# A change to a kernel

A Trainium2 kernel in raw Bass. Each change is traced through the code before it is run; then its result is given, and at the end why.

## The inputs

From the reference program:

~~~python
D_MODEL = 1024
BATCH = 1
SEQ = 512
DEPTH = 1
CHUNK = 64
Q_BLOCK = 128
PLE_DIM = 256
D_MIX = D_MODEL
D_ATTN = D_MIX // 2
D_CONV = D_MIX - D_ATTN
N_HEADS_A = 4
HEAD_DIM_V = D_ATTN // N_HEADS_A
HEAD_DIM_QK = HEAD_DIM_V // 2
CONV_WIDTH = 3
N_IN_PARTS = 8
D_IN = 4 * D_ATTN + 4 * D_CONV
EPS = 1e-6
SUBLN_EPS = 1e-5
N_META = 16
MLA_HEADS = 8
MLA_Q_RANK = 384
MLA_KV_RANK = 256
MLA_NOPE = 128
MLA_ROPE = 64
MLA_V = 128
ROPE_HALF = MLA_ROPE // 2
ROPE_THETA = 10000.0
GLA_HEADS = 4
GLA_DK = D_MODEL // 2
GLA_DV = D_MODEL
GLA_HK = GLA_DK // GLA_HEADS
GLA_HV = GLA_DV // GLA_HEADS
GLA_GATE_RANK = 16
GLA_TAU = 16.0
GLA_CHUNK = 16
PEER_HEADS = 8
PEER_NKEYS = 128
PEER_EXPERTS = PEER_NKEYS * PEER_NKEYS
PEER_QDIM = 256
PEER_HALF = PEER_QDIM // 2
PEER_TOPK = 16
PEER_BLOCK = 16
SPLITS = (MLA_Q_RANK, MLA_KV_RANK, MLA_ROPE, GLA_DK, GLA_DK, GLA_DV, GLA_GATE_RANK, GLA_DV, D_MODEL, D_MODEL)
_drawn_inputs = setup_inputs
def setup_inputs(seed=0):
    out = dict(first_inputs(seed))
    for name, value in second_inputs(seed + 1).items():
        if name != "x":
            out[name + "_2"] = value
    return out
def setup_inputs(seed=0):
    import zlib
    import numpy as np
    out = dict(_drawn_inputs(seed))
    spreads = {}
    factors = {'lambda_k1': 2.709,
     'lambda_q2': 2.903,
     'subln_gain': 3.712,
     'post_norm_gain': 2.822,
     'ple_norm_gain': 4.058,
     'norm_mix_2': 3.971,
     'mla_q_norm_2': 8.0,
     'mla_kv_norm_2': 8.0,
     'qn_nope_2': 8.0,
     'qn_pe_2': 8.0,
     'kn_nope_2': 8.0,
     'kn_pe_2': 8.0,
     'gla_b_a_2': 3.8,
     'gla_norm_2': 22.13,
     'norm_ffn_2': 25.768}
    for name, (base, spread) in spreads.items():
        noise = np.random.default_rng([zlib.crc32(name.encode()), seed]).standard_normal(out[name].shape)
        drawn = base * np.exp(spread * noise) if base else spread * noise
        out[name] = __import__('jax').numpy.asarray(drawn.astype(out[name].dtype))
    for name, factor in factors.items():
        out[name] = (out[name] * factor).astype(out[name].dtype)
    return out
~~~

## The kernel

This version passes the check below. Parts that the changes do not touch are left out, as marked.

~~~python
from contextlib import ExitStack
import numpy as np
import concourse.bass as bass
from concourse import mybir
F32 = mybir.dt.float32
BF16 = mybir.dt.bfloat16
F32R = mybir.dt.float32r
U32 = mybir.dt.uint32
ALU = mybir.AluOpType
ACT = mybir.ActivationFunctionType
AX_X = mybir.AxisListType.X
P = 128
D = 1024
KD = D // P
T = 512
TT = T // P
META = 16
TM = T + META
# ... lines 19 to 26 left out
ROPE = 64
SCALE_M = (128 + ROPE) ** -0.5
HG = 4
# ... lines 30 to 38 left out
HALF = 64
# ... lines 40 to 56 left out
for _name, _n in (("ident", P), ("ones", P), ("heads64", P), ("rot", P), ("iota", P), ("dist", T),
                  ("levels", 8 * P), ("reset", TM), ("cos", TM), ("sin", TM)):
# ... lines 59 to 61 left out
VEC = {}
_at = 0
for _name, _n in (("pre", 8), ("mix", 8), ("subln", 1), ("conv", 12), ("post", 8), ("ple", 8), ("qnorm", 3),
                  ("kvnorm", 2), ("qn", 1), ("kn", 1), ("qp", 1), ("kp", 1), ("ba", 4), ("gnorm", 2),
# ... lines 66 to 70 left out
WEIGHTS = ([(name, 8, 256, True) for name in FRONT]
           + [(f"wo{m}", 8, 256, True) for m in range(4)] + [("ple", 2, 1024, False)]
           + [(f"pg{m}", 8, 256, True) for m in range(4)]
# ... lines 74 to 80 stand in the diff
           + [(f"{g}{m}", 8, 256, True) for m in range(4) for g in ("tb", "ob")]
           + [(f"w2{m}", 8, 256, True) for m in range(4)] + [(f"pq{m}", 8, 256, True) for m in range(HP)])
WSLOT = 2048
PIECE = 512
NW = 4
NU = 2
WN = {w[0]: n for n, w in enumerate(WEIGHTS)}
WAT = {}
_at = 0
for _name, _k, _n, _ in WEIGHTS:
# ... lines 91 to 93 left out
UNITS_A = [(h, i) for h in range(HA) for i in range(TT)]
UNITS_M = [(h, i) for h in range(HM) for i in range(TT)]
# ... lines 96 to 107 stand in the diff
    jobs += [("S", 0), ("S", 1)]
    for u, (h, i) in enumerate(UNITS_A):
# ... lines 110 to 127 left out
    for n, name in enumerate(PARTS):
        jobs.append(({"qn": "uqn", "qp": "uqp", "kn": "kn"}[name[0:2]], int(name[2:])))
        if n == 0:
            jobs.append(("ss", "kpe"))
        if n >= 1:
            jobs.append(("ss", PARTS[n - 1]))
        if n == 1:
            jobs.append(("rot", "kpe"))
        if n >= 3 and PARTS[n - 3][0:2] == "qp":
            jobs.append(("rot", int(PARTS[n - 3][2:])))
# ... lines 138 to 140 left out
    for u, (h, i) in enumerate(UNITS_M):
# ... lines 142 to 145 left out
            jobs.append(("MS", u + 2))
        if u in SIDE_M:
# ... lines 148 to 154 stand in the diff
            jobs.append(("z", h + 1))
        jobs += [("lev", h, 4), ("lev", h, 5), ("oa", h), ("lev", h, 6), ("lev", h, 7), ("kd", h), ("st", h), ("go", h)]
    jobs.append(("gg", 0))
    jobs += [("ss", f"g{h}") for h in range(HG)]
    jobs += [("gg", h) for h in range(1, HG)]
# ... lines 160 to 188 left out
def build(nc, A):
    ctx = ExitStack()
    with ctx:
        def sb(name, shape, dt=F32):
            return ctx.enter_context(nc.sbuf_tensor(name, shape, dt))
        def sem(name):
            return ctx.enter_context(nc.semaphore(name))
# ... lines 196 to 199 left out
        wring, wparts = both("wring", [P, (NW + NU) * WSLOT])
# ... lines 201 to 210 left out
        def C(name, a=0, b=None):
            at, n = CONST[name]
            return cst[:, at + a:at + (n if b is None else b)]
        def V(name, i=0):
            at, _ = VEC[name]
            return vec[:, at + i:at + i + 1]
        def view(start, *dims):
            n = int(np.prod(dims))
            assert start + n <= AREA, (start, dims)
            flat = area[:, start:start + n]
            if len(dims) == 1:
                return flat
            if len(dims) == 2:
                return flat.rearrange("p (a b) -> p a b", a=dims[0])
            return flat.rearrange("p (a b c) -> p a b c", a=dims[0], b=dims[1])
        def blocks(start, width=T):
# ... lines 227 to 263 left out
        ckv = view(17024, 2, TM)
# ... lines 265 to 267 left out
        kp = sq_hi[:, 3 * TM:4 * TM]
        rot_tmp = view(19584, 1056)
        gq = sqbuf[:, 0:HG * T].rearrange("p (a b) -> p a b", a=HG)
        gk = view(21376, HG, TM)
        gv = view(15488, TT, 1024)
# ... lines 273 to 277 left out
        gaT = view(23488, TM)
# ... lines 279 to 291 left out
        at = 10240
# ... lines 293 to 315 left out
            flat2 = ap.bitcast(BF16).rearrange("p (z n) -> p z n", z=2)
            return [flat2[:, z, :].rearrange("p (a b) -> p a b", a=dims[0]) for z in range(2)]
# ... lines 318 to 327 stand in the diff
                 for i in range(2)]
        coef = [rt[:, :, :].rearrange("p a b -> p (a b)")[:, 0:2048].rearrange("p (j t) -> p j t", j=EG),
# ... lines 330 to 332 left out
        wa2_sb = C("dist")[0:16, :]
# ... lines 334 to 348 left out
        query_up = sem("query_up")
# ... lines 350 to 367 left out
        stats_ready = sem("stats_ready")
        exp_done = sem("exp_done")
# ... lines 370 to 375 stand in the diff
        cumulated = sem("cumulated")
# ... lines 377 to 422 left out
        def flat(key):
            return pair(key).rearrange("p a b -> p (a b)")
        def when_filled(eng, key):
            eng.wait_ge(filled[JOB[key] % NPAIR], JOB[key] // NPAIR + 1)
        def when_emptied(eng, key):
            eng.wait_ge(emptied[JOB[key] % NPAIR], JOB[key] // NPAIR + 1)
        def fills(ins, key):
            ins.then_inc(filled[JOB[key] % NPAIR], 1)
        def empties(ins, key):
            ins.then_inc(emptied[JOB[key] % NPAIR], 1)
        def slot(ring, index, name):
            _, k, n, _ = WEIGHTS[WN[name]]
# ... lines 435 to 444 left out
        def norm_sq(name):
            k = NORM[name]
            return sqbuf if NORMS[k][2] else small_sq[k % 2]
# ... lines 448 to 452 left out
        def _(sp):
            sp.dma_start(vec[:, :], A["vecs"]).then_inc(first_consts, 16)
            sp.dma_start(cst[:, 0:2 * P], A["consts"][:, 0:2 * P]).then_inc(first_consts, 16)
            for m in range(4):
                sp.dma_start(resid[:, 2 * m:2 * m + 2, 0:T], A["xT"][:, 2 * m:2 * m + 2, :]).then_inc(x_first[m], 16)
                part = slice(512 * m, 512 * m + 512)
                sp.dma_start(wring[:, part], A["weights"][:, part]).then_inc(w_first[m], 16)
            for g, (name, k, n, _) in enumerate(WEIGHTS):
# ... lines 461 to 463 left out
                if before == "pg3":
                    for m in range(4):
# ... lines 466 to 471 stand in the diff
                sp.dma_start(wring[:, at:at + k * n],
# ... lines 473 to 488 left out
            def load_u(g):
                if g >= 2:
                    sp.wait_ge(u_split, g - 1)
                sp.dma_start(u_raw[g % 2], A["uT"][g, :, :]).then_inc(u_in[g % 2], 16)
# ... lines 493 to 550 left out
        def _(pe):
# ... lines 552 to 558 left out
            def pieces(width):
                return ((0, 0, HALF_M), (HALF_M, HALF_M, HALF_M)) if width == TM else ((0, 0, T),)
            def project(key, name, tiles, src, k_tiles, width=T):
# ... lines 562 to 565 left out
                base = MF.start if width == TM else 0
                for a, m in enumerate(tiles):
                    for at, src_at, n in pieces(width):
                        c = base + a * 512 + at
                        for k in range(k_tiles):
                            mm = pe.matmul(out[:, c:c + n], w[:, k, m * P:(m + 1) * P],
                                           src[:, k, src_at:src_at + n], start=(k == 0), stop=(k == k_tiles - 1))
# ... lines 573 to 576 left out
            def three(out, a_parts, b_parts, first, last):
                (a_up, a_low), (b_up, b_low) = a_parts, b_parts
                pe.matmul(out, a_up, b_up, start=first, stop=False)
                pe.matmul(out, a_up, b_low, start=False, stop=False)
# ... lines 581 to 587 stand in the diff
                out = flat(key)
# ... lines 589 to 601 stand in the diff
                claim(key)
                up, low = split_arrived(f"{key[0]}{key[1]}")
                for m in range(2):
                    d = slice(m * P, (m + 1) * P)
                    for n, k in enumerate(order):
                        if (key[1] == 0 if first is None else first) and m == 0 and n % 2 == 0:
                            pe.wait_ge(pair_split, 4 * turn + n // 2 + 1)
                        mm = three(pair(key)[:, m, :], (up[:, k, d], low[:, k, d]),
                                   (parts[0][:, k, :], parts[1][:, k, :]), n == 0, n == KD - 1)
                fills(mm, key)
            def tokens_h(key, tiles):
                name = f"{key[0]}{key[1]}"
                claim(key)
                up, low = split_arrived(name)
                for a, t in enumerate(tiles):
                    n = P if t < TT else META
                    for k in range(KD):
                        mm = three(flat(key)[0:n, a * 256:a * 256 + 256], h_parts(k, t * P, n),
                                   (up[:, k, :], low[:, k, :]), k == 0, k == KD - 1)
                fills(mm, key)
            def tokens(key, name, tiles, src, k_tiles, col0, width):
# ... lines 623 to 627 left out
                for t in tiles:
                    n = P if t < TT else META
                    t0 = META + t * P if t < TT else 0
                    for c in range(0, width, 512):
                        for k in range(k_tiles):
                            mm = pe.matmul(out[0:n, at:at + 512], src[:, k, t0:t0 + n],
# ... lines 634 to 640 stand in the diff
                sq = norm_sq(name)
                out = flat(key)
                base = MF.start if width == TM else 0
                for a, starts in enumerate(groups):
# ... lines 645 to 651 stand in the diff
                key = ("ss", name)
                if pairs[0] == 0:
                    claim(key)
                sq = norm_sq(name)[:, 0:KD * width].rearrange("p (k t) -> p k t", k=KD)
                for m in pairs:
                    pe.wait_ge(squares, 4 * BIG.index(name) + m + 1)
                    for k in (2 * m, 2 * m + 1):
                        for at, n in ((0, T), (T, META)) if width == TM else ((0, T),):
                            mm = pe.matmul(flat(key)[:, at:at + n], ones, sq[:, k, at:at + n],
# ... lines 661 to 663 left out
            ident, ones, heads64 = C("ident"), C("ones"), C("heads64")
# ... lines 665 to 667 left out
            fills(pe.matmul(flat(("lam",))[:, 0:2], ones, small[:, 0:2], start=True, stop=True), ("lam",))
            def first_query(m):
# ... lines 670 to 677 left out
                up, low = W_parts("q0")
# ... lines 679 to 685 left out
            def first_key():
                key = ("k", 0)
                claim(key)
                up, low = split_arrived("k0")
# ... lines 690 to 695 left out
            def first_value():
                key = ("v", 0)
                claim(key)
                up, low = split_arrived("v0")
# ... lines 700 to 767 left out
            def mix_out(m, a, ks):
# ... lines 769 to 771 left out
                up, low = split_arrived(f"wo{m}")
# ... lines 773 to 801 left out
            def latent_query(c, pairs):
# ... lines 803 to 805 left out
                up, low = split_arrived(f"cq{c}")
                for m in pairs:
                    pe.wait_ge(gained_low, 4 + m + 1)
                    for k in (2 * m, 2 * m + 1):
                        for a in range(2 - c):
                            d = slice(a * P, (a + 1) * P)
                            mm = three(pair(key)[:, a, :], (up[:, k, d], low[:, k, d]),
# ... lines 813 to 815 left out
            big_sums("mix", TM, (0, 1, 2))
            latent_query(0, (0,))
# ... lines 818 to 834 stand in the diff
                if kind == "qn":
                    if m == 0:
                        pe.wait_ge(normed, NORM["cq"] + 1)
                    project(("uqn", m), f"uqn{m // 2}", (2 * (m % 2), 2 * (m % 2) + 1), cq, 3)
                elif kind == "qp":
                    project(("uqp", m), "uqp", (2 * m, 2 * m + 1), cq, 3)
                else:
                    if m == 0:
                        pe.wait_ge(normed, NORM["ckv"] + 1)
                    project(("kn", m), "ukv0", (m,), ckv, 2, TM)
            def sum_part(name):
                kind = name[0:2]
                if kind == "qn":
                    sums(name, ones, [[0], [T]])
                elif kind == "qp":
                    sums(name, heads64, [[0], [T]])
                else:
                    sums(name, ones, [[0]], TM)
# ... lines 853 to 859 stand in the diff
                    rotate_key()
                if n >= 3 and PARTS[n - 3][0:2] == "qp":
                    m = int(PARTS[n - 3][2:])
                    claim(("rot", m))
                    pe.wait_ge(normed, NORM[f"qp{m}"] + 1)
                    for a in range(2):
                        mm = pe.matmul(pair(("rot", m))[:, a, :], C("rot"), qp[:, 2 * m + a, :], start=True, stop=True)
                    fills(mm, ("rot", m))
            sum_part(PARTS[-1])
            for t in range(TT + 1):
                tokens(("mv", t), "ukv1", (t,), ckv, 2, 0, 1024)
            def scores_m(u):
                h, i = UNITS_M[u]
                key = ("MS", u)
                claim(key)
# ... lines 875 to 880 stand in the diff
                for at, n in ((0, HALF_M), (HALF_M, HALF_M)) if nk == TM else ((0, nk),):
                    pe.matmul(out[:, at:at + n], qn[:, h, i * P:(i + 1) * P], kn[:, h, at:at + n], start=True, stop=False)
                    mm = pe.matmul(out[:, at:at + n], qp[r:r + 64, h // 2, i * P:(i + 1) * P], kp[r:r + 64, at:at + n],
                                   start=False, stop=True)
                fills(mm, key)
            def side_m(key):
                g = key[0]
                if g == "gq":
# ... lines 889 to 898 stand in the diff
                when_emptied(pe, ("MT", TT * h + TT - 1))
# ... lines 900 to 903 left out
                fills(pe.matmul(flat(key)[:, 0:T], mvm[0:META, h * P:(h + 1) * P], mptm[0:META, :],
# ... lines 905 to 907 left out
            for u, (h, i) in enumerate(UNITS_M):
# ... lines 909 to 912 left out
                for b in range(i + 1):
                    pe.transpose(flat(("MT", u))[:, b * P:(b + 1) * P],
                                 mp[:, u % 3, META + b * P:META + (b + 1) * P], ident)
                fills(pe.transpose(flat(("MT", u))[0:META, 512:640], mp[:, u % 3, 0:META], ident), ("MT", u))
# ... lines 917 to 938 left out
            def gate_quarter(h, q):
# ... lines 940 to 943 left out
                up, low = split_arrived(f"ta{h}") if q == 0 else W_parts(f"ta{h}")
                d = slice(m * P, (m + 1) * P)
                for k in range(4 * (q % 2), 4 * (q % 2) + 4):
                    mm = three(pair(key)[:, m, :], (up[:, k, d], low[:, k, d]), h_parts(k, 0, T), k == 0, k == KD - 1)
                if q == 3:
                    fills(mm, key)
            def output_quarter(h, q):
# ... lines 951 to 955 left out
                for k in range(4 * (q % 2), 4 * (q % 2) + 4):
                    mm = pe.matmul(pair(key)[:, m, :], W(f"oa{h}")[:, k, m * P:(m + 1) * P], ya[:, k, :],
# ... lines 958 to 966 stand in the diff
                key = ("kd", h)
# ... lines 968 to 971 left out
                fills(pe.transpose(flat(key)[0:META, 512:640], kl[0][:, T:TM], ident), key)
            def inside_chunks(h):
# ... lines 974 to 976 left out
                for e in range(2):
                    for c in range(TT):
                        pe.matmul(pair(key)[:, e, c * P:(c + 1) * P], gv[:, c, h * HV + e * P:h * HV + (e + 1) * P],
# ... lines 980 to 1033 left out
            def raw_query(h, pairs):
# ... lines 1035 to 1037 left out
                up, low = split_arrived(f"pq{h}")
# ... lines 1039 to 1076 left out
            def pre(g):
                pe.wait_ge(u_split, g + 1)
                for j in range(EG):
                    if g:
                        pe.wait_ge(gelu_done, EG * (g - 1) + j + 1)
                    hidden(ps[:, j, :], u_hl[g % 2], j).then_inc(pre_done, 1)
# ... lines 1083 to 1134 left out
        def _(act):
# ... lines 1136 to 1140 left out
            def copy_out(key, dst, src, func=ACT.Copy, scale=1.0):
                when_filled(act, key)
                empties(act.activation(dst, src, func, scale=scale), key)
            def square(name, dst, src):
                k = NORM[name]
                back = 1 if (NORMS[k][2] or NORMS[k - 1][2]) else 2
                if k >= back:
                    when_filled(act, ("ss", NORMS[k - back][0]))
                act.activation(dst, src, ACT.Square).then_inc(squared, 1)
# ... lines 1150 to 1159 left out
            def square_two(name, m, src, width=T):
# ... lines 1161 to 1163 left out
                dst = sqbuf[:, 0:KD * width].rearrange("p (k t) -> p k t", k=KD)[:, 2 * m:2 * m + 2, :]
                act.activation(dst, src, ACT.Square).then_inc(squares, 1)
# ... lines 1166 to 1180 left out
            act.activation(W_parts("k0")[0], W("k0"), ACT.Copy).then_inc(part_rounded, 1)
# ... lines 1182 to 1184 left out
            def round_h(turn, name, width):
                for k in range(KD):
# ... lines 1187 to 1190 left out
                    act.activation(h_upper[:, k, 0:width], normed_x[:, k, 0:width], ACT.Copy).then_inc(h_rounded_k, 1)
# ... lines 1192 to 1213 left out
            def round_pair(n, parts, k, src):
                act.wait_ge(pair_made, n + 1)
                act.activation(parts[0][:, k:k + 2, :], src[:, k:k + 2, :], ACT.Copy).then_inc(pair_rounded, 1)
# ... lines 1217 to 1264 left out
            for m in range(4):
                when_filled(act, ("ple", m))
                square_two("ple", m, pair(("ple", m)))
                copy_out(("ple", m), eT[:, 2 * m:2 * m + 2, :], pair(("ple", m)))
# ... lines 1269 to 1271 left out
            for m in range(4):
                copy_out(("pg", m), sgT[:, 2 * m:2 * m + 2, :], pair(("pg", m)), ACT.Sigmoid)
# ... lines 1274 to 1279 left out
            when_filled(act, ("ss", "mix"))
            when_emptied(act, ("cq", 0))
# ... lines 1282 to 1295 stand in the diff
                key = part_job(name)
                sq = norm_sq(name)
                when_filled(act, key)
                if name[0:2] == "kn":
                    square(name, sq[:, 0:TM], flat(key)[:, MF])
                else:
                    square(name, sq[:, 0:1024].rearrange("p (a b) -> p a b", a=2), pair(key))
# ... lines 1303 to 1307 left out
            for t in range(TT + 1):
                if t < TT:
                    copy_out(("mv", t), mv[:, t, :], flat(("mv", t)))
                else:
                    copy_out(("mv", t), mvm[0:META, :], flat(("mv", t))[0:META, :])
# ... lines 1313 to 1323 left out
            def copy_gv(g, t):
                key = ("gv", g, t)
                cols = slice(256 * g, 256 * g + 256)
                if t < TT:
                    copy_out(key, gv[:, t, cols], flat(key)[:, 0:256])
                else:
                    copy_out(key, gvm[0:META, cols], flat(key)[0:META, 0:256])
            exps_m(0)
            exps_m(1)
            for u, (h, i) in enumerate(UNITS_M):
# ... lines 1334 to 1337 left out
                act.activation(mptm[0:META, i * P:(i + 1) * P], flat(key)[0:META, 512:640], ACT.Copy)
                empties(act.activation(mpt[:, i, 0:i + 1, :], flat(key)[:, 0:(i + 1) * P].rearrange(
                    "p (b t) -> p b t", b=i + 1), ACT.Copy), key)
                if u in SIDE_M:
                    key = SIDE_M[u]
                    g, m = key[0:2]
# ... lines 1344 to 1354 stand in the diff
            def decay_terms(h):
                key = ("z", h)
# ... lines 1357 to 1362 left out
                act.activation(la, flat(key)[:, 0:TM], ACT.Identity, bias=V("ba", h))
                empties(act.activation(b, flat(key)[:, 0:TM], ACT.Abs, bias=V("ba", h)), key)
                when_emptied(act, key)
# ... lines 1366 to 1372 stand in the diff
            for h in range(HG):
                b = bc[h % 2]
# ... lines 1375 to 1414 left out
            def sigmoid(m):
                if m < 2:
                    act.wait_ge(pair_made, 8 + HG)
# ... lines 1418 to 1441 left out
            act.activation(h_hl[0], hs, ACT.Copy).then_inc(h_rounded, 1)
            def query(h):
# ... lines 1444 to 1447 left out
                if HP - 4 <= h < HP - 2:
                    name = f"pq{h + 2}"
                    act.wait_ge(w_in[WN[name] % NW], 16 * (WN[name] // NW + 1))
                    act.activation(W_parts(name)[0], W(name), ACT.Copy).then_inc(query_up, 1)
            def round_u(g):
# ... lines 1453 to 1457 left out
                act.activation(u_hl[g % 2][0], u_raw3[g % 2], ACT.Copy).then_inc(u_rounded, 1)
# ... lines 1459 to 1481 left out
            def round_v(g):
# ... lines 1483 to 1485 left out
                act.activation(v_hl[g % 2][0], v_raw[g % 2], ACT.Copy).then_inc(v_rounded, 1)
            def round_coefs(g):
                for j in range(EG):
                    act.wait_ge(coef_mult, EG * g + j + 1)
                    act.activation(c_hl[g % 2][0][:, j, :], coef[g % 2][:, j, :], ACT.Copy).then_inc(coef_rounded, 1)
# ... lines 1491 to 1503 left out
            act.activation(w_hi, entT[:, 2, :], ACT.Copy).then_inc(gates_rounded, 1)
# ... lines 1505 to 1530 left out
        def _(dve):
# ... lines 1532 to 1536 left out
            def inverse(name, width):
                dve.wait_ge(rooted, NORM[name] + 1)
                return rt[:, NORM[name] % 2, 0:width]
            def scale_by(dst, src, gain, r, last=None):
                ins = dve.scalar_tensor_tensor(dst, src, gain, r, ALU.mult, ALU.mult)
                if last:
                    ins.then_inc(normed, 1)
# ... lines 1544 to 1570 left out
            def split_norm(turn, name, gain, width, between={}):
# ... lines 1572 to 1576 left out
                for k in range(KD):
                    ins = dve.scalar_tensor_tensor(normed_x[:, k, 0:width], resid[:, k, 0:width], V(gain, k), r,
# ... lines 1579 to 1590 left out
            def stats_a(u):
# ... lines 1592 to 1596 left out
                for m in range(2):
                    ins = dve.scalar_tensor_tensor(probs[:, u % 3, m, 0:nk], C("dist", T - nk, T), -SLOPES[h] / SCALE_A,
# ... lines 1599 to 1619 left out
            def conv_part(m):
                for a in (2 * m, 2 * m + 1):
                    dst = mixin[:, 4 + a, :]
# ... lines 1623 to 1693 left out
            def scale_latent(c):
                r = rt[:, NORM["mix"] % 2, 0:T]
                when_filled(dve, ("cq", c))
                if c == 0:
                    ins = dve.tensor_tensor(cq[:, 0:2, :], pair(("cq", 0)), r.unsqueeze(1).to_broadcast([P, 2, T]),
                                            ALU.mult)
                else:
                    ins = dve.tensor_tensor(cq[:, 2, :], flat(("cq", 1))[:, 0:T], r, ALU.mult)
                empties(ins, ("cq", c))
            split_norm(1, "mix", "mix", TM, {3: lambda: scale_latent(0), 6: lambda: scale_latent(1)})
            when_emptied(dve, ("cq", 1))
            r = inverse("cq", T)
            for k in range(3):
                scale_by(cq[:, k, :], cq[:, k, :], V("qnorm", k), r, k == 2)
# ... lines 1708 to 1714 stand in the diff
                when_filled(dve, key)
                empties(dve.tensor_tensor(tmp, turned, sin, ALU.mult), key)
                link(dve.tensor_tensor(dst, dst, cos, ALU.mult))
                when_emptied(dve, key)
                dve.tensor_tensor(dst, dst, tmp, ALU.add).then_inc(roped, 1)
            def part(name):
# ... lines 1721 to 1723 left out
                if kind == "kn":
                    return kn[:, m, :], flat(key)[:, MF], r[:, 0:TM]
                return ((qn if kind == "qn" else qp)[:, 2 * m:2 * m + 2, :], pair(key),
                        r[:, 0:1024].rearrange("p (a b) -> p a b", a=2))
            def copy_part(name):
                dst, src, _ = part(name)
# ... lines 1730 to 1736 stand in the diff
                dst, _, r = part(name)
                inverse(name, TM)
                when_emptied(dve, part_job(name))
                scale_by(dst, dst, V(name[0:2]), r, True)
                if n >= 2 and PARTS[n - 2][0:2] == "qp":
                    b = int(PARTS[n - 2][2:])
                    rope(b + 1, ("rot", b), qp[:, 2 * b:2 * b + 2, :], pair(("rot", b)),
                         C("cos", META, TM).unsqueeze(1).to_broadcast([P, 2, T]),
                         C("sin", META, TM).unsqueeze(1).to_broadcast([P, 2, T]),
                         rot_tmp[:, 0:1024].rearrange("p (a b) -> p a b", a=2))
            def stats_m(u):
# ... lines 1748 to 1752 left out
                link(dve.memset(unit_scores(u)[0:CHUNK, META + nk - CHUNK:META + nk], NEG))
# ... lines 1754 to 1790 left out
            def cumulate(h):
# ... lines 1792 to 1794 left out
                dve.tensor_tensor_scan(b, C("reset"), la, 0.0, ALU.mult, ALU.add).then_inc(cumulated, 1)
# ... lines 1796 to 1803 left out
            for h in range(HG):
                for n in range(1, 8):
# ... lines 1806 to 1811 left out
                    dve.tensor_tensor(kl[n % 2][:, 0:T], gk[:, h, 0:T], wl[n % 2], ALU.mult).then_inc(level_qk, 1)
# ... lines 1813 to 1816 left out
                    if n == 5:
                        dve.wait_ge(decays, h + 1)
                        dve.tensor_tensor(qb, qb, gq[:, h, :], ALU.mult).then_inc(qb_ready, 1)
# ... lines 1820 to 1828 left out
                dve.tensor_tensor(kl[0], kl[0], gk[:, h, :], ALU.mult).then_inc(kd_ready, 1)
# ... lines 1830 to 1840 left out
                for c in range(1, TT):
                    ins = dve.scalar_tensor_tensor(state[:, c, :], state[:, c - 1, :], dec[:, c - 1:c],
# ... lines 1843 to 1850 left out
            dve.wait_ge(normed, NORM[f"g{HG - 1}"] + 1)
# ... lines 1852 to 1881 left out
            for k in range(KD):
                ins = dve.scalar_tensor_tensor(hs[:, k, :], xs[:, k, :], V("ffn", k), r, ALU.mult, ALU.mult)
# ... lines 1884 to 1912 left out
            for h in range(HP):
# ... lines 1914 to 1921 left out
                for lo, hi, at, n in ((0, 4, 0, TOPK), (4, TOPK, CA, 4)):
                    ins = dve.tensor_tensor(cand[:, :, at:at + (hi - lo) * n].rearrange("p t (a b) -> p t a b", b=n),
# ... lines 1924 to 1928 left out
                ins = dve.tensor_tensor(ent[:, :, 2, heads], best, best[:, :, 0:1].to_broadcast([P, TT, TOPK]),
# ... lines 1930 to 1955 left out
            for t in range(TT):
                e3 = ent[:, t, 2, :].rearrange("p (h k) -> p h k", h=HP)
                ins = dve.tensor_tensor(e3, e3, bsum[:, t, :].unsqueeze(2).to_broadcast([P, HP, TOPK]), ALU.mult)
# ... lines 1959 to 1974 left out
            def add_quad(n):
# ... lines 1976 to 1978 left out
                dst = stage[:, piece % 2, :].rearrange("p (j t) -> p t j", t=HALF)
# ... lines 1980 to 1983 left out
            def split_u(g, piece):
# ... lines 1985 to 1988 left out
                ins = dve.tensor_tensor(u_hl[g % 2][1][:, k, :], u_raw3[g % 2][:, k, :], u_hl[g % 2][0][:, k, :],
# ... lines 1990 to 2035 left out
        def _(pool):
            pool.wait_ge(first_consts, 32)
            def split_group(i):
                name = SPLIT[i]
                g = WN[name]
                _, k, n, _ = WEIGHTS[g]
# ... lines 2042 to 2044 left out
                up, low = W_parts(name)
# ... lines 2046 to 2054 left out
                for d in parts:
                    ins = nc.gpsimd.tensor_tensor(low[:, d, :], W(name)[:, d, :], up[:, d, :], ALU.subtract)
                ins.then_inc(weights_split, 1)
            def lower_first(i):
                name = SPLIT[i]
                up, low = W_parts(name)
                for m in range(4):
# ... lines 2062 to 2068 left out
                    ins = nc.gpsimd.tensor_tensor(low[:, k, :], W(name)[:, k, :], up[:, k, :], ALU.subtract)
# ... lines 2070 to 2083 left out
            def split_u(g):
                pool.wait_ge(u_rounded, g + 1)
                for k in range(KD):
                    ins = nc.gpsimd.tensor_tensor(u_hl[g % 2][1][:, k, :], u_raw3[g % 2][:, k, :],
# ... lines 2088 to 2102 left out
def tables():
    c = np.zeros((P, NCONST), np.float32)
    def put(name, m):
        at, n = CONST[name]
# ... lines 2107 to 2111 left out
    rot = np.zeros((P, P), np.float32)
    for m in range(P):
        low = m % ROPE < ROPE // 2
# ... lines 2115 to 2118 left out
    at = T - P + r[:, None]
# ... lines 2120 to 2136 left out
def kernel(**inputs):
# ... lines 2138 to 2147 left out
        at, n = VEC[name]
# ... lines 2149 to 2164 left out
    put("lam", np.stack([x["lambda_q1"][0], x["lambda_q2"][0], x["lambda_k1"][0], x["lambda_k2"][0]], 1))
    put("eps", np.full((P, 1), EPS, f))
    put("subeps", np.full((P, 1), SUBLN_EPS, f))
    w1, w2 = x["w_in"][0], x["w_in_2"][0]
    part = {}
    def cut(name, m, width=256):
        for n in range(m.shape[1] // width):
            part[f"{name}{n}"] = m[:, n * width:(n + 1) * width]
    for n, g in enumerate(("q", "k", "v", "za", "b", "c", "u", "zc")):
        cut(g, w1[:, n * 512:(n + 1) * 512])
    at = 0
    two = {}
    for g, n in (("cq", 384), ("ckv", 256), ("kpe", 64), ("gq", 512), ("gk", 512), ("gv", 1024), ("ga", 16),
                 ("gg", 1024), ("ta", 1024), ("tb", 1024)):
        two[g] = w2[:, at:at + n]
# ... lines 2180 to 2187 stand in the diff
    part["uqp"] = uq[:, :, 128:192].reshape(384, 512)
    ukv = x["mla_w_ukv_2"][0].reshape(256, HM, 256)
    part["ukv0"], part["ukv1"] = ukv[:, :, 0:128].reshape(256, 1024), ukv[:, :, 128:256].reshape(256, 1024)
    part["ple"] = x["w_ple_proj"][0]
    for g, m in (("wo", x["w_out"][0]), ("pg", x["w_ple_gate"][0]), ("gq", two["gq"]), ("gv", two["gv"]),
                 ("gg", two["gg"]), ("ta", two["ta"]), ("tb", two["tb"]), ("oa", x["w_o_mla_2"][0]),
                 ("ob", x["w_o_gla_2"][0]), ("w2", x["w_out_2"][0]), ("pq", x["peer_w_q_2"][0])):
        cut(g, m)
    weights = np.concatenate([part[n].reshape(k, P, c).transpose(1, 0, 2).reshape(P, k * c) for n, k, c, _ in WEIGHTS],
# ... lines 2197 to 2199 left out
    arrays = {
        "xT": feature_major(x["x"][0]), "metaT": feature_major(x["meta_2"]), "pT": feature_major(x["p"][0, 0]),
        "consts": tables(), "vecs": vecs, "weights": np.ascontiguousarray(weights),
        "wa2": x["gla_w_a2_2"][0], "keysT": np.ascontiguousarray(x["peer_keys_2"][0].transpose(2, 0, 1)),
        "uT": np.ascontiguousarray(u.transpose(1, 4, 3, 2, 0)).reshape(GROUPS, P, KD * EG * P),
        "vT": np.ascontiguousarray(v.transpose(1, 0, 2, 3)).reshape(GROUPS, P, EG * D),
# ... lines 2206 to 2219 left out
~~~

## The check

Each version is built for the chip and then run in the instruction-level simulator with its race detector on. The run must end, and the outputs must be finite and agree with the reference within bounds. A version can fail by a data race, a semaphore race, a deadlock, NaN or inf, wrong values, a read of memory that it has not written, or a refusal by the build. The simulator fills memory that was never written with NaN and refuses most reads of bytes that still belong to an earlier tile.

## Change 1, to the kernel above

~~~diff
--- before.py
+++ after.py
@@ -74,7 +74,7 @@
            + [("cq0", 8, 256, True), ("cq1", 8, 128, True), ("ckv0", 8, 128, True), ("ckv1", 8, 128, True),
               ("kpe0", 8, 128, True), ("uqn0", 3, 512, False), ("uqn1", 3, 512, False), ("uqp", 3, 512, False),
               ("ukv0", 2, 1024, False), ("ukv1", 2, 1024, False), ("gq0", 8, 256, True), ("gq1", 8, 256, True)]
-           + [(f"gk{h}", 8, 128, True) for h in range(HG)] + [("ga0", 8, 16, True)]
+           + [(f"gk{h}", 8, 128, True) for h in range(HG)]
            + [(f"gv{g}", 8, 256, True) for g in range(4)]
            + [(f"{g}{m}", 8, 256, g == "ta") for m in range(4) for g in ("ta", "oa")]
            + [(f"gg{m}", 8, 256, True) for m in range(4)]
@@ -96,12 +96,13 @@
 SIDE_A = {u: (name[:-1], int(name[-1]))
           for u, name in zip((0, 1, 2, 3, 4, 5, 6, 7, 8, 9, 11, 13, 15), FRONT[3:])}
 PARTS = [f"qn{m}" for m in range(4)] + [f"qp{m}" for m in range(2)] + [f"kn{h}" for h in range(HM)]
-SIDES = ([("gq", m, a) for m in (0, 1) for a in (0, 1)] + [("gk", h) for h in range(HG)] + [("ga", 0)]
-         + [("gv", g, t) for g in range(3) for t in range(TT + 1)])
+SIDES = ([("gq", m, a) for m in (0, 1) for a in (0, 1)] + [("gk", h) for h in range(HG)]
+         + [("gv", g, t) for g in range(3) for t in range(TT + 1)] + [("gv", 3, 0)])
 SIDE_M = dict(zip([u for u in range(len(UNITS_M)) if UNITS_M[u][1]], SIDES))
 assert len(SIDE_M) == len(SIDES)
 HALF_M = TM // 2
 MF = slice(T - HALF_M, T + HALF_M)
+EARLY, LATE = slice(0, ROPE), slice(P - ROPE, P)
 def psum_jobs():
     jobs = [("lam",), ("ss", "n1")]
     jobs += [("q", 0), ("k", 0), ("turn",), ("v", 0)]
@@ -148,7 +149,7 @@
             jobs.append(SIDE_M[u])
     jobs.append(("MO", HM - 1))
     jobs.append(("z", 0))
-    jobs += [("gv", 3, t) for t in range(TT + 1)]
+    jobs += [("gv", 3, t) for t in range(1, TT + 1)]
     for h in range(HG):
         jobs += [("lev", h, 0), ("ta", h)] + [("lev", h, n) for n in (1, 2, 3)]
         if h + 1 < HG:
@@ -318,10 +319,10 @@
         h_hl = halves(sqbuf[:, 0:KD * T], KD)
         def split_halves(hi, lo, *dims):
             return [ap.bitcast(BF16).rearrange("p (a b) -> p a b", a=dims[0]) for ap in (hi, lo)]
-        u_raw = [wring[:, 4096:8192], view(16384, 4096)]
+        u_raw = [wring[:, 2048:6144], view(16384, 4096)]
         u_raw3 = [r.rearrange("p (k n) -> p k n", k=KD) for r in u_raw]
-        u_hl = [split_halves(wring[:, 8192:10240], wring[:, 0:2048], KD),
-                split_halves(wring[:, 10240:12288], wring[:, 2048:4096], KD)]
+        u_hl = [split_halves(wring[:, 10240:12288], wring[:, 6144:8192], KD),
+                split_halves(wring[:, 8192:10240], wring[:, 0:2048], KD)]
         v_raw = [view(0, EG, D), view(4096, EG, D)]
         v_hl = [halves(view(8192, 4096), EG), halves(view(12288, 4096), EG)]
         gslot = [ones_at[:, 2048 * i:2048 * i + 2048].rearrange("p (n j t) -> p n j t", n=PIECES, j=EG)
@@ -370,6 +371,7 @@
         probs_ready = sem("probs_ready")
         x2_ready = sem("x2_ready")
         roped = sem("roped")
+        kp_doubled = sem("kp_doubled")
         neg_max = sem("neg_max")
         mprobs = sem("mprobs")
         zbias = sem("zbias")
@@ -466,6 +468,9 @@
                         sp.wait_ge(x2_ready, m + 1)
                         sp.dma_start(A["x2"][:, 2 * m:2 * m + 2, :], resid[:, 2 * m:2 * m + 2, 0:T]
                                      ).then_inc(x2_stored, 16)
+                if name == "gq1":
+                    sp.wait_ge(roped, 1)
+                    sp.dma_start(kp[EARLY, :], kp[LATE, :]).then_inc(kp_doubled, 16)
                 if before:
                     when_filled(sp, last_job(before))
                 at = (g % NW) * WSLOT
@@ -581,7 +586,7 @@
                 return pe.matmul(out, a_low, b_up, start=False, stop=last)
             def h_parts(k, a, n):
                 return h_upper[:, k, a:a + n], h_lower[:, k, a:a + n]
-            def project_h(key, width=T, rows=P, ready=None, meta_first=False, tiles=None):
+            def project_h(key, width=T, ready=None, tiles=None):
                 name = f"{key[0]}{key[1]}"
                 claim(key)
                 up, low = split_arrived(name)
@@ -589,13 +594,13 @@
                 if tiles is None:
                     tiles = range(max(1, WEIGHTS[WN[name]][2] // P))
                 for m in tiles:
-                    for at, n in ((0, T), (T, META)) if width == TM else ((0, T),):
+                    for at, _, n in pieces(width):
                         for k in range(KD):
                             if ready is not None and m == 0 and at == 0:
                                 pe.wait_ge(h_ready, ready + k + 1)
-                            d = slice(m * P, m * P + rows)
-                            c = (T if at == 0 else T - META) if meta_first else (m - tiles[0]) * 512 + at
-                            mm = three(out[0:rows, c:c + n], (up[:, k, d], low[:, k, d]),
+                            d = slice(m * P, (m + 1) * P)
+                            c = (m - tiles[0]) * 512 + at + (MF.start if width == TM else 0)
+                            mm = three(out[:, c:c + n], (up[:, k, d], low[:, k, d]),
                                        h_parts(k, at, n), k == 0, k == KD - 1)
                 fills(mm, key)
             def project_parts(key, parts, turn, order=range(KD), first=None):
@@ -634,7 +639,7 @@
                                            w[:, k, col0 + c:col0 + c + 512], start=(k == 0), stop=(k == k_tiles - 1))
                         at += 512
                 fills(mm, key)
-            def sums(name, ones, groups, width=T):
+            def sums(name, ones, groups, width=T, rows=slice(0, P)):
                 key = ("ss", name)
                 claim(key)
                 pe.wait_ge(squared, squared_count(name))
@@ -645,7 +650,7 @@
                     for at, src_at, w in pieces(width):
                         o = base + a * 512 + at
                         for n, c in enumerate(starts):
-                            mm = pe.matmul(out[:, o:o + w], ones, sq[:, c + src_at:c + src_at + w],
+                            mm = pe.matmul(out[:, o:o + w], ones[rows, :], sq[rows, c + src_at:c + src_at + w],
                                            start=(n == 0), stop=(n == len(starts) - 1))
                 fills(mm, key)
             def big_sums(name, width=T, pairs=range(4)):
@@ -818,17 +823,18 @@
             big_sums("mix", TM, (3,))
             latent_query(0, (1, 2, 3))
             latent_query(1, range(4))
-            project_h(("ckv", 0), TM, ready=KD, meta_first=True)
+            project_h(("ckv", 0), TM, ready=KD)
             sums("cq", ones, [[0, T, 2 * T]])
-            project_h(("ckv", 1), TM, meta_first=True)
-            project_h(("kpe", 0), TM, meta_first=True)
+            project_h(("ckv", 1), TM)
+            project_h(("kpe", 0), TM)
             sums("ckv", ones, [[0, TM]], TM)
             def rotate_key():
                 claim(("rot", "kpe"))
                 pe.wait_ge(normed, NORM["kpe"] + 1)
                 rotated = flat(("rot", "kpe"))[:, MF]
                 for at in (0, HALF_M):
-                    mm = pe.matmul(rotated[:, at:at + HALF_M], C("rot"), kp[:, at:at + HALF_M], start=True, stop=True)
+                    mm = pe.matmul(rotated[:, at:at + HALF_M], C("rot")[LATE, :], kp[LATE, at:at + HALF_M],
+                                   start=True, stop=True)
                 fills(mm, ("rot", "kpe"))
             def project_part(name):
                 kind, m = name[0:2], int(name[2:])
@@ -853,7 +859,7 @@
             for n, name in enumerate(PARTS):
                 project_part(name)
                 if n == 0:
-                    sums("kpe", heads64, [[0]], TM)
+                    sums("kpe", heads64, [[0]], TM, LATE)
                 if n >= 1:
                     sum_part(PARTS[n - 1])
                 if n == 1:
@@ -875,6 +881,7 @@
                 if u == 0:
                     pe.wait_ge(normed, NORM["kn7"] + 1)
                     pe.wait_ge(roped, 3)
+                    pe.wait_ge(kp_doubled, 16)
                 r = 64 * (h % 2)
                 out = unit_scores(u)
                 nk = META + (i + 1) * P
@@ -889,10 +896,8 @@
                     project_h(key, tiles=(key[2],))
                 elif g == "gk":
                     project_h(key, TM)
-                elif g == "gv":
+                else:
                     tokens_h(key, (key[2],))
-                else:
-                    project_h(key, TM, rows=16)
             def outputs_m(h):
                 key = ("MO", h)
                 claim(key)
@@ -958,9 +963,9 @@
                                    start=(k == 0), stop=(k == KD - 1))
                 if q == 3:
                     fills(mm, key)
-            when_emptied(pe, ("ga", 0))
+            when_emptied(pe, ("kpe", 0))
             decay_input(0)
-            for t in range(TT + 1):
+            for t in range(1, TT + 1):
                 tokens_h(("gv", 3, t), (t,))
             when_emptied(pe, ("gv", 3, TT))
             def decayed_keys(h):
@@ -1282,14 +1287,20 @@
             act.activation(sqbuf[:, 0:2 * T].rearrange("p (a b) -> p a b", a=2), cq[:, 0:2, :], ACT.Square)
             when_emptied(act, ("cq", 1))
             square("cq", sqbuf[:, 2 * T:3 * T], cq[:, 2, :])
-            copy_out(("ckv", 0), ckv[:, 0, :], flat(("ckv", 0))[:, T - META:2 * T])
+            def copy_tm(key, dst, rows=slice(0, P)):
+                when_filled(act, key)
+                act.activation(dst[rows, 0:META], flat(key)[rows, MF.start + T:MF.stop], ACT.Copy)
+                empties(act.activation(dst[rows, META:TM], flat(key)[rows, MF.start:MF.start + T], ACT.Copy), key)
+            copy_tm(("ckv", 0), ckv[:, 0, :])
             root("cq", T)
-            copy_out(("ckv", 1), ckv[:, 1, :], flat(("ckv", 1))[:, T - META:2 * T])
+            copy_tm(("ckv", 1), ckv[:, 1, :])
             when_emptied(act, ("ckv", 1))
             square("ckv", norm_sq("ckv")[:, 0:2 * TM].rearrange("p (k t) -> p k t", k=2), ckv)
-            copy_out(("kpe", 0), kp, flat(("kpe", 0))[:, T - META:2 * T])
+            when_filled(act, ("kpe", 0))
+            act.activation(gaT[0:16, :], flat(("kpe", 0))[0:16, MF], ACT.Copy)
+            copy_tm(("kpe", 0), kp, LATE)
             when_emptied(act, ("kpe", 0))
-            square("kpe", norm_sq("kpe")[:, 0:TM], kp)
+            square("kpe", norm_sq("kpe")[LATE, 0:TM], kp[LATE, :])
             root("ckv", TM)
             root("kpe", TM)
             def square_part(name):
@@ -1344,11 +1355,9 @@
                     if g == "gq":
                         copy_out(key, gq[:, 2 * m + key[2], :], flat(key)[:, 0:T], scale=HK ** -0.5)
                     elif g == "gk":
-                        copy_out(key, gk[:, m, :], flat(key)[:, 0:TM])
-                    elif g == "gv":
+                        copy_out(key, gk[:, m, :], flat(key)[:, MF])
+                    else:
                         copy_gv(*key[1:])
-                    else:
-                        copy_out(key, gaT[0:16, :], flat(key)[0:16, 0:TM])
                 if u + 2 < len(UNITS_M):
                     exps_m(u + 2)
             copy_m(HM - 1)
@@ -1366,7 +1375,7 @@
                 link(act.activation(b, b, ACT.Exp, scale=-1.0))
                 act.activation(b, b, ACT.Ln, bias=C("ones", 0, 1)).then_inc(zbias, 1)
             decay_terms(0)
-            for t in range(TT + 1):
+            for t in range(1, TT + 1):
                 copy_gv(3, t)
             def copy_go(h):
                 copy_out(("go", h), oT[:, 2 * h:2 * h + 2, :], pair(("go", h)))
@@ -1708,7 +1717,7 @@
             r = inverse("ckv", TM)
             for k in range(2):
                 scale_by(ckv[:, k, :], ckv[:, k, :], V("kvnorm", k), r, k == 1)
-            scale_by(kp, kp, V("kp"), inverse("kpe", TM), True)
+            scale_by(kp[LATE, :], kp[LATE, :], V("kp")[LATE, :], inverse("kpe", TM)[LATE, :], True)
             def rope(n, key, dst, turned, cos, sin, tmp):
                 if n:
                     dve.wait_ge(roped, n)
@@ -1730,7 +1739,8 @@
                 dve.wait_ge(squared, squared_count(name))
                 empties(dve.tensor_copy(dst, src), part_job(name))
             copy_part(PARTS[0])
-            rope(0, ("rot", "kpe"), kp, flat(("rot", "kpe"))[:, MF], C("cos"), C("sin"), rot_tmp[:, 0:TM])
+            rope(0, ("rot", "kpe"), kp[LATE, :], flat(("rot", "kpe"))[LATE, MF], C("cos")[LATE, :], C("sin")[LATE, :],
+                 rot_tmp[LATE, 0:TM])
             for n, name in enumerate(PARTS):
                 if n + 1 < len(PARTS):
                     copy_part(PARTS[n + 1])
@@ -2180,8 +2190,7 @@
         at += n
     part["cq0"], part["cq1"] = two["cq"][:, 0:256], two["cq"][:, 256:384]
     cut("ckv", two["ckv"], 128)
-    part["kpe0"] = np.concatenate([two["kpe"], two["kpe"]], 1)
-    part["ga0"] = two["ga"]
+    part["kpe0"] = np.concatenate([two["ga"], two["kpe"][:, 16:], two["kpe"]], 1)
     cut("gk", two["gk"], 128)
     uq = x["mla_w_uq_2"][0].reshape(384, HM, 192)
     cut("uqn", uq[:, :, 0:128].reshape(384, 1024), 512)
~~~

### Trace

1. The diff, in order.
   - WEIGHTS loses `ga0`.
   - SIDES loses `("ga", 0)` and gains `("gv", 3, 0)`; EARLY and LATE are new; the late gv list starts at t=1.
   - `u_raw` and `u_hl` move inside `wring`.
   - `kp_doubled` is new, with a DMA `kp[LATE]` to `kp[EARLY]` on SP at `gq1`.
   - `project_h` splits TM at 264 columns and starts at column 248.
   - `sums` gains `rows`; `rotate_key` and the kpe sums use LATE.
   - `scores_m` waits for `kp_doubled`; the ga branch goes and the PE's wait becomes `("kpe", 0)`.
   - ACT gains `copy_tm`, writes `gaT` early, and copies gk from MF.
   - DVE scales and ropes LATE rows only.
   - The host packs `kpe0` as ga, kpe[16:], kpe.

2. Does `kpe0` still fit? The widths are 16 + 48 + 64 = 128, matching `("kpe0", 8, 128, True)`. Output rows 0..15 are ga, 16..63 filler, 64..127 kpe in order. LATE is 64..128, so it holds the whole rope key.

3. `project_h` at TM. HALF_M = 264 and MF = 248..776. The pieces are (0, 264) and (264, 264), at c = 248..512 and 512..776. Each stays in one 512-column bank, with its own start flag per k chain. For width T the piece is (0, T), so c = (m - tiles[0])*512 as before. With `ready=KD`, all eight `h_ready` waits come in the first piece, before the second reads columns 264..527. `pieces` is defined above in the same function.

4. Token order. The h columns are 512 real, then 16 meta. `copy_tm` takes MF.start+T = 760..776 into 0..16, and 248..760 into 16..528, giving meta first as ckv and kp need. The gk and gaT copies take MF whole: real first, as their old 0:TM copies did. All are ACT reads of PSUM, which is legal; the targets are fp32 SBUF.

5. Is `copy_tm` signalled early? Only the second activation carries `empties`. The first precedes it on ACT, and the Trainium skill's ScalarE queue is strict FIFO, so the increment follows both reads. `when_emptied(act, ("kpe", 0))` precedes the square of `kp[LATE, :]`. The gaT activation stands before them too, so PE's `when_emptied(pe, ("kpe", 0))` before `decay_input(0)` covers the gaT write.

6. Do the early gaT bytes hit something live? gaT is 23488..24016 in `area`, just after gk (21376..23488). The printed views ckv 17024..18080, rot_tmp 19584..20640 and gv 15488..19584 do not touch it. The remaining views of that phase are left out. Nothing printed conflicts; this stays a residual risk.

7. The kpe sum. Square writes `norm_sq("kpe")[LATE, 0:TM]`; the matmul reads `sq[rows]` and `ones[rows, :]` with rows 64..128, so the unwritten rows are not read. The output still has 128 rows. With a block matrix the upper 64 sum to zero and the root with eps is finite; DVE reads `inverse(...)[LATE, :]` only. Both operands start at partition 64, a permitted row tile.

8. Rotation. `C("rot")[LATE, :]` with `kp[LATE]` contracts 64 rows. The table works by `m % ROPE`, so outputs 64..127 depend on rows in the same block. DVE reads `[LATE, MF]`, cos, sin and rot_tmp at LATE: all start partitions are 64, so no mismatched-quadrant inputs arise. The columns of the two pieces stay in separate banks.

9. The doubling DMA. SP waits `roped >= 1`, which the kpe rope's final add raises. Later increments only add more, and the following ropes wait for earlier counts, so 1 can be met only by rope 0 first. The DMA reads LATE and writes EARLY: separate rows. Earlier users of the EARLY bytes (mix sums, by the sqbuf name) precede ACT's squares through `when_filled(act, ("ss", "mix"))`, and the chain ACT, PE, DVE, SP carries that on. The PE waits for `kp_doubled >= 16`, a full single-DMA count, at u=0 before any score.

10. Can that SP wait deadlock? Indices: kpe0 29, uqn0 30, uqn1 31, uqp 32, ukv0 33, ukv1 34, gq0 35, gq1 36. Rope 0 needs qn0 and the rot job issued after qn1, both from uqn0, plus sums. Those weights were issued before 36. Nothing behind gq1 is needed, so the wait closes.

11. SIDES count. Units with i≥1: 8*3 = 24. SIDES: 4 + 4 + 15 + 1 = 24, assert holds. First (u=1) is gq 0 0, a middle one (u=13, the tenth) is gv 0 1, and the last, u=31, is gv 3 0. PE and ACT both reach it through SIDE_M, then MO 7, z 0 and gv 3 1..4 in the job order. Is gv3 loaded by u=31? It is index 44; its ring slot was held by gk3 at 40, finished long before. The new write is `gv[:, 0, 768:1024]`, 16256..16512, lying between columns already written in this phase by gv 2 0 and gv 0 1.

12. Ring shift. Weights: FRONT 16, wo 4, ple 1, pg 4, then 5, 3, 2, 2, gk 4, gv 4, ta/oa 8, gg 4, tb/ob 8, w2 4, pq 8 = 77. pq4..pq7 are 73..76, slots 1, 2, 3, 0; before they were 2, 3, 0, 1. `u_raw[0]` moves from slots 2,3 to 1,2: still pq4 and pq5. `u_hl[0]` lower moves from slot 0 to 3: still pq6. `u_hl[1]` lower moves from slot 1 to 0: still pq7.

13. Upper slots. Split groups fall from 68 to 67 if SPLIT follows the True flags. pq7 goes from index 67 (slot 1) to 66 (slot 0), and pq6 from slot 0 to slot 1. `u_hl[0]` upper is now 10240 (pq6) and `u_hl[1]` 8192 (pq7). The swap matches, so the existing waits on pq jobs still guard the same data. The u views are 4096 and 2048 wide and disjoint: 0..2048, 2048..6144, 6144..8192, 8192..10240, 10240..12288.

14. The job list is one shorter after z 0, so later pairs rotate by one. `JOB[key] % NPAIR` is used by the printed helpers on both sides. Any fixed pair in the left-out lines cannot be judged.

15. Weighing. No printed line gives a fault. The riskiest new access is the SBUF-to-SBUF DMA into `kp[EARLY]`; `sp.wait_ge(roped, 1)` and `pe.wait_ge(kp_doubled, 16)` close it. Second is early gaT, closed against the printed views only. The forecast is a pass.

Verdict before the run: it passes the check (chance of passing: 84 in 100).

### Result

The version passed the check. It also gave the right result on a Trainium2 chip.

## Why change 1 passed

A near version failed with a data race:

~~~text
RaceCondition: Single-core race (core 0)
WRITE(wring) without proper synchronization with prior op READ(wring) which is Activation instruction #492, but this WRITE is only synchronized with Activation instructions through #489. The current op is SDMA packets on HWDGE queue of SP (qSPDynamicHW) engines 0,1,2,3,4,5,6,7,8,9,10,11,12,13,14,15 (#98 on engine 0).
Prior Instruction I-14034 : ACT Activation wait:S[w_in3]>=304 out=[dt.float32r@wring_parts_set+10240:[[12288, 128], [1, 2048]]] in=[dt.float32@wring_set+6144:[[12288, 128], [1, 2048]], 0, 1, 0] func=ActivationFunctionType.Copy  update:S[query_up]++1
[cut]
~~~

From that version to this one:

~~~diff
--- before.py
+++ after.py
@@ -320,8 +320,8 @@
         def split_halves(hi, lo, *dims):
             return [ap.bitcast(BF16).rearrange("p (a b) -> p a b", a=dims[0]) for ap in (hi, lo)]
-        u_raw = [wring[:, 4096:8192], view(16384, 4096)]
+        u_raw = [wring[:, 2048:6144], view(16384, 4096)]
         u_raw3 = [r.rearrange("p (k n) -> p k n", k=KD) for r in u_raw]
-        u_hl = [split_halves(wring[:, 8192:10240], wring[:, 0:2048], KD),
-                split_halves(wring[:, 10240:12288], wring[:, 2048:4096], KD)]
+        u_hl = [split_halves(wring[:, 10240:12288], wring[:, 6144:8192], KD),
+                split_halves(wring[:, 8192:10240], wring[:, 0:2048], KD)]
         v_raw = [view(0, EG, D), view(4096, EG, D)]
         v_hl = [halves(view(8192, 4096), EG), halves(view(12288, 4096), EG)]
~~~

The easiest place to break was far from the rotary-key edit. Dropping `ga0` leaves 77 weights, so `pq4`, `pq5`, `pq6`, `pq7` have indices 73 to 76 and, through `(g % NW) * WSLOT`, ring slots 1, 2, 3, 0 instead of 2, 3, 0, 1. The line that keeps this right is `u_raw = [wring[:, 2048:6144], ...]`: the first expert load lands on slots 1 and 2, again `pq4` and `pq5`.

The near version kept `wring[:, 4096:8192]`, slots 2 and 3. Its message names an ACT Copy reading `wring_set+6144` after `w_in3>=304`. Since 304 / 16 = 19, that is index 75, `pq6` in slot 3, rounded by `act.activation(W_parts(name)[0], W(name), ACT.Copy)`. The SP write was ordered with ACT only through #489, and this read is #492. The SP write is likely `load_u(0)`; its DMA line is printed, but the message gives no address for the write.

The Copy's output at 10240 also confirms the upper swap: `pq6` is split group 65 of 67, upper slot 1, which `u_hl[0]` now takes. The rule comes from the ring arithmetic in the code; the unordered pair comes from the message. The run and chip result both support the passing version.

The trace in hindsight. Steps 12 and 13 decided it. Recounted: 77 weights, `pq6` at 75 in slot 3, 67 split groups if SPLIT follows the True flags, `pq6` upper at 10240. The near version's message agrees with these places. The trace did not state the hazard of the old placement, a load over `pq6` while ACT still reads it.



Steps 6, 9, 13 and 14 rested in part on left-out lines: the other `area` views, the earlier users of `kp`'s bytes, the waits before the first `load_u`, and fixed pairs after the job list shrank. The pass settles these for the check; the chip's right result agrees with it.

To carry over. When an entry is removed from a list that assigns ring slots by index modulo the ring size, recompute the slots of the last entries and compare them with every hard-coded slice that reuses the ring, for both the raw and the split ring.
